# A change to a kernel

A Trainium2 kernel in raw Bass. Each change is traced through the code before it is run; then its result is given, and at the end why.

## The inputs

From the reference program:

~~~python
D_MODEL = 1024
BATCH = 1
SEQ = 256
DEPTH = 2
MEM_LEN = 256
HEAD_DIM = 128
A_HEADS = 8
B_HEADS = 8
A_WIDTH = A_HEADS * HEAD_DIM
B_WIDTH = B_HEADS * HEAD_DIM
EVEN_WIDTH = A_WIDTH + B_WIDTH
EVEN_IN = 3 * A_WIDTH + 3 * B_WIDTH + EVEN_WIDTH
C_WIDTH = D_MODEL
C_BLOCKS = 8
C_BLOCK_DIM = C_WIDTH // C_BLOCKS
CONV_WIDTH = 4
RG_C = 8.0
D_HEADS = 8
D_WIDTH = D_HEADS * HEAD_DIM
ODD_WIDTH = C_WIDTH + D_WIDTH
ODD_IN = C_WIDTH + 3 * D_WIDTH + ODD_WIDTH
HGRN_CHUNK = 32
RET_CHUNK = 64
MOBA_BLOCK = 256
MOBA_TOPK = 3
MOBA_QCHUNK = 16
ROPE_THETA = 500000.0
ROPE_DIM = HEAD_DIM // 4
RET_THETA = 10000.0
XA_HEADS = 4
XA_HEAD_DIM = 128
XA_WIDTH = XA_HEADS * XA_HEAD_DIM
N_EVEN = (DEPTH + 1) // 2
N_ODD = DEPTH // 2
EPS = 1e-6
kernel_name = 'hybrid_hgrn2_moba_rglru_retention'
~~~

The reference program's inputs, by name, type and shape:

~~~text
x: float32 [1, 256, 1024]
mem: float32 [1, 256, 1024]
positions: int32 [1, 256]
hgrn_lb_logits: float32 [3, 1024]
ev_norm: float32 [1, 1024]
ev_w_in: float32 [1, 1024, 8192]
ev_hgrn_gain: float32 [1, 1024]
ev_w_out: float32 [1, 2048, 1024]
od_norm: float32 [1, 1024]
od_w_in: float32 [1, 1024, 6144]
od_conv_w: float32 [1, 4, 1024]
od_conv_b: float32 [1, 1024]
od_rg_wa: float32 [1, 8, 128, 128]
od_rg_ba: float32 [1, 1024]
od_rg_wx: float32 [1, 8, 128, 128]
od_rg_bx: float32 [1, 1024]
od_rg_lambda: float32 [1, 1024]
od_ret_gain: float32 [1, 1024]
od_ret_bias: float32 [1, 1024]
od_w_out: float32 [1, 2048, 1024]
xa_norm: float32 [2, 1024]
xa_mem_norm: float32 [2, 1024]
xa_wq: float32 [2, 1024, 512]
xa_wkv: float32 [2, 1024, 1024]
xa_wo: float32 [2, 512, 1024]
final_norm: float32 [1024]
~~~

## The kernel

This version passes the check below. Parts that the changes do not touch are left out, as marked.

~~~python
from contextlib import ExitStack
import numpy as np
import concourse.bass as bass
from concourse import mybir
F32 = mybir.dt.float32
F32R = mybir.dt.float32r
I32 = mybir.dt.int32
ALU = mybir.AluOpType
ACT = mybir.ActivationFunctionType
AX_X = mybir.AxisListType.X
P = 128
S = 256
D = 1024
KC = D // P
T = S // P
# ... lines 16 to 28 left out
PARAM_ROWS = [("ev_norm", 8), ("hgrn_lb_logits", 24), ("ev_hgrn_gain", 8), ("od_norm", 8), ("od_conv_w", 32),
              ("od_conv_b", 8), ("od_rg_ba", 8), ("od_rg_bx", 8), ("od_rg_lambda", 8), ("od_ret_gain", 8),
              ("od_ret_bias", 8), ("xa_norm", 16), ("xa_mem_norm", 16)]
PARAM_AT, N_ROWS = {}, 0
for _name, _rows in PARAM_ROWS:
    PARAM_AT[_name] = N_ROWS
    N_ROWS += _rows
C_INV_RET, C_INV_MOBA, C_SIGN_RET, C_SIGN_MOBA, C_LOG_G, N_CONST = 0, 1, 2, 3, 4, 12
SLABS = []
for _g in range(2):
    SLABS += [("A", "f", "F", _g), ("A", "q", "F", _g), ("A", "i", "T", _g), ("A", "z", "F", _g)]
for _g in range(2):
    SLABS += [("B", "q", "F", _g), ("B", "k", "F", _g), ("B", "v", "T", _g), ("B", "z", "F", _g)]
SLABS += [("OUT0", (0, 0), "T", 0), ("OUT0", (0, 1), "T", 0), ("OUT0", (1, 0), "T", 0), ("OUT0", (1, 1), "T", 0)]
SLABS += [("XA0", "k", "F", 0), ("XA0", "q", "F", 0), ("XA0", "v", "T", 0), ("XA0", "o", "W", 0), ("XA1", "k", "F", 0)]
for _g in range(2):
    SLABS += [("C", "x", "F", _g), ("C", "z", "F", _g)]
for _g in range(2):
    SLABS += [("D", "q", "F", _g), ("D", "k", "F", _g), ("D", "v", "T", _g), ("D", "z", "F", _g)]
SLABS += [("OUT1", (0, 0), "T", 0), ("OUT1", (0, 1), "T", 0), ("OUT1", (1, 0), "T", 0), ("OUT1", (1, 1), "T", 0)]
SLABS += [("XA1", "v", "T", 0), ("XA1", "q", "F", 0), ("XA1", "o", "W", 0)]
NSLAB = len(SLABS)
def slab(stage, part, g=0):
    return [n for n, s in enumerate(SLABS) if s[0] == stage and s[1] == part and s[3] == g][0]
# ... lines 53 to 60 left out
def hybrid_trunk(nc, I, out):
    with ExitStack() as ctx:
        def sb(name, shape, dt=F32):
            return ctx.enter_context(nc.sbuf_tensor(name, shape, dt))
        def sem(name):
            return ctx.enter_context(nc.semaphore(name))
# ... lines 67 to 69 left out
        xT_hi = sb("xT_hi", [P, KC, S], F32R)
        xT_lo = sb("xT_lo", [P, KC, S], F32R)
        y_hi = sb("y_hi", [P, 2 * KC, S], F32R)
        y_lo = sb("y_lo", [P, 2 * KC, S], F32R)
        x_sb = sb("x_residual", [P, T, D])
        memT = sb("memT", [P, KC, S])
        W = sb("work", [P, 6, 1024])
        v_sb = sb("v_rows", [P, T, 512])
        zs = sb("z_silu", [P, 4, S])
        att = sb("att", [P, 4, S])
        kend_rows = sb("kend_rows", [P, T, 4, P])
        states = sb("states", [P, 4, NCH - 1, P])
        prm_rows = sb("prm_rows", [P, 2, P])
# ... lines 83 to 91 left out
        dist = sb("dist", [P, 3 * P])
        dmask = sb("dmask", [P, 4, 3 * P])
        trig = sb("trig", [P, 4, S])
# ... lines 95 to 100 stand in the diff
        rg_w = states_row[:, 0:2048].rearrange("p (m h c) -> p m h c", m=4, h=4)
# ... lines 102 to 108 stand in the diff
        w_landed = [sem(f"w_landed{i}") for i in range(2)]
        hi_ready = sem("hi_ready")
        lo_ready = sem("lo_ready")
# ... lines 112 to 118 stand in the diff
        pos_landed = sem("pos_landed")
        rg_landed = [sem(f"rg_landed{g}") for g in range(2)]
        fgain_landed = sem("fgain_landed")
# ... lines 122 to 133 left out
        sumsq = sem("sumsq")
# ... lines 135 to 137 left out
        turned = sem("turned")
# ... lines 139 to 186 left out
        root_ready = sem("root_ready")
        h_ready = sem("h_ready")
# ... lines 189 to 197 stand in the diff
            c = PARAM_AT[name] + k
            return prm[:, c:c + 1]
        def dram_slab(n):
            stage, part, kind, g = SLABS[n]
            if stage in ("A", "B"):
                col = {"A": "qfi", "B": "qkv"}[stage].find(part) * D + 3 * D * (stage == "B")
                if part == "z":
                    col = 6 * D + D * (stage == "B")
                return I["ev_w_in"][0][:, col + 512 * g:col + 512 * g + 512].rearrange("(k p) n -> p k n", p=P)
            if stage in ("C", "D"):
                col = {"x": 0, "q": D, "k": 2 * D, "v": 3 * D, "z": 4 * D + D * (stage == "D")}[part]
                return I["od_w_in"][0][:, col + 512 * g:col + 512 * g + 512].rearrange("(k p) n -> p k n", p=P)
            if stage in ("OUT0", "OUT1"):
                w = I["ev_w_out" if stage == "OUT0" else "od_w_out"][0]
                kh, c = part
                return w[D * kh:D * kh + D, 512 * c:512 * c + 512].rearrange("(k p) n -> p k n", p=P)
            layer = int(stage[2])
            if part == "q":
                return I["xa_wq"][layer].rearrange("(k p) n -> p k n", p=P)
            if part in "kv":
                c = 512 * (part == "v")
                return I["xa_wkv"][layer][:, c:c + 512].rearrange("(k p) n -> p k n", p=P)
            return I["xa_wo"][layer].rearrange("(k p) n -> p k n", p=P)
        def raw_quarter(n, q):
            kind = SLABS[n][2]
            r = raw[:, n % 2, :]
            if kind == "F":
                return r.rearrange("p (k c) -> p k c", k=KC)[:, :, P * q:P * q + P]
            if kind == "T":
                return r.rearrange("p (k c) -> p k c", k=KC)[:, 2 * q:2 * q + 2, :]
            return r.rearrange("p (k c) -> p k c", k=4)[:, 2 * (q % 2):2 * (q % 2) + 2,
                                                        512 * (q // 2):512 * (q // 2) + 512]
        def ring_quarter(ring, n, q):
            return ring[:, q, :].rearrange("p (k c) -> p k c", k=KC if SLABS[n][2] == "F" else 2)
# ... lines 232 to 235 left out
        def filled(eng, n, u, half=0):
            kind = SLABS[n][2]
            eng.wait_ge(quarter_used, 4 * n + (2 * u + 2 if kind == "F" else 2 * half + 2 if kind == "W" else 4))
# ... lines 239 to 243 left out
        @block.sync
        def _(sp):
# ... lines 246 to 251 stand in the diff
                if n >= 2:
                    sp.wait_ge(lo_ready, 4 * (n - 1))
                if n == slab("B", "z", 0):
                    sp.dma_start(mem_rows, I["mem"][0].rearrange("(t p) d -> p t d", p=P)).then_inc(mem_landed, 16)
                if n == slab("C", "x", 0):
                    for m, name in enumerate(("od_rg_wa", "od_rg_wx")):
                        for g in range(2):
                            sp.dma_start(rg_w[:, 2 * g + m], I[name][0][4 * g:4 * g + 4].rearrange(
# ... lines 260 to 271 stand in the diff
        @block.gpsimd
        def _(pool):
# ... lines 274 to 312 left out
            def chunk_ends(g):
                pool.wait_ge(b_ready, g + 1)
                bc = wview(2).rearrange("p (c s) -> p c s", s=HGRN_CHUNK)
                pool.tensor_tensor(wview(5).rearrange("p (c s) -> p c s", s=HGRN_CHUNK),
# ... lines 317 to 320 left out
                pool.tensor_tensor(wview(1), wview(1), wview(5), ALU.mult).then_inc(kend_ready, 1)
# ... lines 322 to 335 left out
            rg_products(1)
            for i in range(5, 8):
# ... lines 338 to 351 stand in the diff
                    return
                if q == 0:
                    act.wait_ge(w_landed[n % 2], 16 * (n // 2 + 1))
                if n >= 1:
                    act.wait_ge(quarter_used, 4 * (n - 1) + q + 1)
                act.activation(ring_quarter(w_hi, n, q), raw_quarter(n, q), ACT.Copy).then_inc(hi_ready, 1)
            def square_half(i, src, c):
                if i and c == 0:
                    act.wait_ge(inv_ready, i)
                for t in range(T):
                    act.drain()
                    last = act.activation(junk[:, 0:512], src[:, t, 512 * c:512 * c + 512], ACT.Square,
# ... lines 364 to 370 stand in the diff
                for k in range(KC):
                    if k % 2 == 0:
                        act.wait_ge(turned, j0 + k // 2 + 1)
                    act.activation(xT_hi[:, k, :], head[k // 2][:, S * (k % 2):S * (k % 2) + S], ACT.Copy,
                                   scale=param(gain, gk + k)).then_inc(xT_hi_ready, 1)
            def mn_high(layer):
                for k in range(KC):
                    act.activation(y_hi[:, k, :], memT[:, k, :], ACT.Copy,
                                   scale=param("xa_mem_norm", KC * layer + k)).then_inc(mn_hi_ready, 1)
# ... lines 380 to 389 left out
            def copy_bank(n, u, dst, s):
                filled(act, n, u)
                act.activation(dst, bank(n, u)[:], ACT.Copy).then_inc(s, 1)
                act.drain().then_inc(free_of(n, u), 1)
            def v_rows(n):
                for t in range(T):
                    copy_bank(n, t, v_sb[:, t, :], v_ready)
            def y_high(i):
                G = i % 4
                act.wait_ge(y_ready, i + 1)
                act.activation(y_hi[:, 4 * G:4 * G + 4, :], y_src(i), ACT.Copy).then_inc(y_hi_ready, 1)
# ... lines 401 to 415 stand in the diff
            act.activation(soft[:, 2, :], soft[:, 1, :], ACT.Exp, scale=-1.0).then_inc(soft_exp, 1)
            def squares_a(g):
                for u in range(2):
                    act.wait_ge(o_psum, 2 * g + u + 1)
                    act.activation(W[:, 5, 512 * u:512 * u + 512], head[u][:], ACT.Square).then_inc(o_square, 1)
            def rstd_a(g):
                for u in range(2):
                    act.wait_ge(ms_psum, 2 * g + u + 1)
                    act.activation(W[:, 5, 512 * u:512 * u + 512], head[2 + u][:], ACT.Ln, bias=st[:, 60:61])
                act.drain()
                act.activation(wview(5), wview(5), ACT.Exp, scale=-0.5).then_inc(o_rstd, 1)
            def stage_a(g):
                f, q, i, z = (slab("A", c, g) for c in "fqiz")
                ahead(f, 0)
                if g:
                    silu(slab("A", "z", 0))
# ... lines 432 to 452 left out
                act.activation(wview(0), wview(0), ACT.Ln).then_inc(lnf_ready, 1)
# ... lines 454 to 458 left out
                act.activation(wview(3), wview(2), ACT.Exp).then_inc(exps_ready, 1)
                act.activation(wview(0), wview(2), ACT.Exp, scale=-1.0).then_inc(exps_ready, 1)
                ahead(i, 1)
                act.wait_ge(bend_ready, g + 1)
                act.activation(wview(5), wview(5), ACT.Exp).then_inc(eend_ready, 1)
# ... lines 464 to 467 left out
                for u in range(2):
                    act.wait_ge(kend_turned, 2 * g + u + 1)
                    act.activation(kend_rows[:, u, :, :].rearrange("p h d -> p (h d)"), head[2 + u][:], ACT.Copy
# ... lines 471 to 474 left out
            def softmax_exp(i, h, moba):
                act.wait_ge(row_max, i)
                for t in range(T):
                    if moba:
                        pr = wview(2, 2)[:, 384 * h + 128 * t:384 * h + 128 + 256 * t]
                    else:
                        pr = wview(2, 2)[:, 512 * h + 256 * t:512 * h + 256 * t + 256]
                    c = 2 * h + t
                    src = pr if moba else head[h][:, 256 * t:256 * t + 256]
                    act.activation(pr, src, ACT.Exp, bias=st[:, 24 + c:25 + c], scale=SCALE,
                                   accum_out=st[:, 32 + c:33 + c]).then_inc(probs, 1)
            def stage_b(g):
                q, k, v, z = (slab("B", c, g) for c in "qkvz")
                ahead(q, 0)
                silu(slab("A", "z", 1) if g == 0 else slab("B", "z", 0))
# ... lines 490 to 503 left out
                else:
                    act.wait_ge(mem_landed, 16)
                    square_half(1, mem_rows, 0)
                    square_half(1, mem_rows, 1)
# ... lines 508 to 513 stand in the diff
                    y_high(1)
                ahead(v, 0)
                copy_bank(k, 1, W[:, 1, 512:1024], k_rows)
                ahead(v, 1)
                ahead(v, 2)
                if g:
                    for j in range(4):
                        act.wait_ge(turned, 4 + j + 1)
                        act.activation(memT[:, 2 * j:2 * j + 2, :], head[j][:].rearrange("p (k t) -> p k t", k=2),
                                       ACT.Copy).then_inc(memT_ready, 1)
# ... lines 524 to 533 left out
            def turned_probs(i, h, cols):
                act.wait_ge(probs_turned, i)
                act.activation(wview(4, 2)[:, cols * h:cols * h + cols], head[h][:, 0:cols], ACT.Copy
                               ).then_inc(probsT_ready, 1)
            def cross(layer):
                X = f"XA{layer}"
                nk, nq, nv, no = (slab(X, c) for c in "kqvo")
# ... lines 541 to 552 left out
                xT_high(1 + 2 * layer, 8 + 8 * layer, "xa_norm", KC * layer)
                ahead(nq, 0)
# ... lines 555 to 558 left out
                act.preload_act_table(ACT.Exp)
                def query(h):
                    act.wait_ge(quarter_used, 4 * nq + h + 1)
                    act.activation(blocks(0)[:, h, :], bank(nq, h % 2, h // 2)[:, 0:S], ACT.Copy).then_inc(q_rows, 1)
                    act.drain().then_inc(free_of(nq, h % 2, h // 2), 1)
                for h in range(4):
                    if h < 3:
                        ahead(nq, h + 1)
                    query(h)
# ... lines 568 to 574 stand in the diff
                softmax_exp(base + 8, 3, False)
                if layer == 0:
                    ahead(nxt, 2)
                    turned_probs(8 + 1, 0, 512)
                    turned_probs(8 + 2, 1, 512)
                    ahead(nxt, 3)
                    v_rows(nv)
                    turned_probs(8 + 3, 2, 512)
                    turned_probs(8 + 4, 3, 512)
# ... lines 584 to 594 stand in the diff
            def out_stage(name, layer, i):
                n = slab(name, (0, 0))
                ahead(n, 0)
                silu(slab("B" if layer == 0 else "D", "z", 1))
# ... lines 599 to 614 left out
                mn_high(layer)
# ... lines 616 to 620 left out
                square_half(i, x_sb, 0)
                ahead(n + 3, 2)
                ahead(n + 3, 3)
            def wo_stage(no, i, ahead_too):
# ... lines 625 to 630 stand in the diff
            stage_a(0)
            stage_a(1)
            stage_b(0)
            for h in range(4):
                turned_probs(h + 1, h, 384)
            stage_b(1)
            out_stage("OUT0", 0, 2)
# ... lines 638 to 645 stand in the diff
            ahead(n, 2)
            copy_bank(n, 0, kx[:, 0:2, :].rearrange("p h t -> p (h t)"), k_rows)
            ahead(n, 3)
            xT_high(2, 12, "od_norm", 0)
            def silu_of_c(g):
                silu(slab("C", "z", g))
# ... lines 652 to 659 left out
            def decays(g):
                act.preload_act_table(ACT.Exp)
                act.drain()
                act.wait_ge(soft_ready, 1)
                for h in range(4):
                    act.activation(blocks(5)[:, h, :], blocks(3)[:, h, :], ACT.Exp,
                                   scale=soft[:, 7, 4 * g + h:4 * g + h + 1])
            def tanhs(g):
                act.drain()
                for h in range(4):
                    last = act.activation(blocks(3)[:, h, :], blocks(3)[:, h, :], ACT.Tanh,
                                          scale=soft[:, 6, 4 * g + h:4 * g + h + 1])
                last.then_inc(decay_ready, 1)
            def root_c(g):
                act.wait_ge(one_minus, g + 1)
                act.activation(wview(3), wview(3), ACT.Sqrt).then_inc(root_ready, 1)
            def stage_c(g):
                cx, z = slab("C", "x", g), slab("C", "z", g)
                cxp = wview(0, 2)[:, 0:4 * (S + 3)].rearrange("p (h t) -> p h t", h=4)
                def rows(u):
                    filled(act, cx, u)
                    if g:
                        act.wait_ge(xf_ready, 2 * g)
                    act.activation(cxp[:, 2 * u:2 * u + 2, 3:S + 3], bank(cx, u)[:].rearrange("p (h t) -> p h t", h=2),
                                   ACT.Copy).then_inc(cx_ready, 1)
                    act.drain().then_inc(free_of(cx, u), 1)
                ahead(cx, 0)
# ... lines 687 to 689 left out
                else:
                    n = slab("XA1", "k")
                    copy_bank(n, 1, kx[:, 2:4, :].rearrange("p h t -> p (h t)"), k_rows)
                ahead(cx, 1)
                if g:
# ... lines 695 to 708 stand in the diff
                ahead(z, 3)
                gate(g, 0)
            def rstd_d(g):
                for u in range(2):
                    act.wait_ge(ms_psum, 4 + 2 * g + u + 1)
                    act.activation(W[:, 4, 512 * u:512 * u + 512], head[u][:], ACT.Ln, bias=st[:, 60:61])
                act.drain()
                act.activation(wview(4), wview(4), ACT.Exp, scale=-0.5).then_inc(o_rstd, 1)
            def dm(g, h):
# ... lines 718 to 720 left out
                act.activation(dmask[:, h, :], dist[:], ACT.Exp, scale=const[:, C_LOG_G + i:C_LOG_G + i + 1],
                               bias=st[:, 61:62]).then_inc(dmask_ready, 1)
            def stage_d(g):
                q, k, v, z = (slab("D", c, g) for c in "qkvz")
# ... lines 725 to 733 left out
                else:
                    silu(slab("D", "z", 0))
# ... lines 736 to 763 left out
                for u in range(2):
                    act.wait_ge(o_psum, 10 + 2 * g + u + 1)
                    act.activation(W[:, 4, 512 * u:512 * u + 512], head[u][:], ACT.Copy).then_inc(o_copied, 1)
                ahead(z, 3)
                for u in range(2):
                    act.wait_ge(cen_psum, 2 * g + u + 1)
                    act.activation(W[:, 5, 512 * u:512 * u + 512], head[2 + u][:], ACT.Square).then_inc(o_square, 1)
                act.preload_act_table_set("natural_log_exp_and_others")
            stage_c(0)
            stage_c(1)
            stage_d(0)
# ... lines 775 to 786 stand in the diff
                n, q = divmod(4 * n + q + 3, 4)
                if n >= NSLAB:
                    return
                dve.wait_ge(hi_ready, 4 * n + q + 1)
                dve.tensor_tensor(ring_quarter(w_lo, n, q), raw_quarter(n, q),
                                  ring_quarter(w_hi, n, q).bitcast(F32), ALU.subtract).then_inc(lo_ready, 1)
            def rstd(i):
                dve.wait_ge(sumsq, 2 * (i + 1))
                dve.tensor_tensor(st[:, 4:6], st[:, 0:2], st[:, 2:4], ALU.add)
                dve.drain()
                dve.tensor_scalar(st[:, 4:6], st[:, 4:6], 1.0 / D, EPS, ALU.mult, ALU.add)
                dve.drain()
                dve.reciprocal(st[:, 4:6], st[:, 4:6]).then_inc(inv_ready, 1)
                dve.wait_ge(rstd_ready, i + 1)
            def norm_rows(i, src, dst):
                rstd(i)
                for c in range(2):
                    for t in range(T):
                        last = dve.tensor_scalar(dst[:, t, 512 * c:512 * c + 512], src[:, t, 512 * c:512 * c + 512],
                                                 st[:, 6 + t:7 + t], None, ALU.mult)
                    last.then_inc(normed, 1)
            def xT_low(i, gain, gk):
                for k in range(KC):
                    dve.wait_ge(xT_hi_ready, KC * i + k - k % 2 + 2)
# ... lines 811 to 813 left out
            def mn_low(layer, use, ks):
                for k in ks:
                    dve.wait_ge(mn_hi_ready, KC * use + k + 1)
                    dve.scalar_tensor_tensor(out=y_lo[:, k, :], in0=memT[:, k, :],
                                             scalar=param("xa_mem_norm", KC * layer + k),
                                             in1=y_hi[:, k, :].bitcast(F32),
                                             op0=ALU.mult, op1=ALU.subtract).then_inc(mn_lo_ready, 1)
            def add_turn(n, c, half=0):
                for t in range(T):
                    filled(dve, n, t, half)
                    dve.tensor_tensor(x_sb[:, t, 512 * c:512 * c + 512], bank(n, t, half)[:],
                                      x_sb[:, t, 512 * c:512 * c + 512], ALU.add).then_inc(x_added, 1)
                dve.drain().then_inc(free_of(n, 0, half), 1)
# ... lines 827 to 837 stand in the diff
            dve.drain()
            dve.tensor_tensor(lbp[:, 3, :], lbp[:, 3, :], lg[:, 2, :], ALU.max)
# ... lines 840 to 843 left out
            lam = prm[:, PARAM_AT["od_rg_lambda"]:PARAM_AT["od_rg_lambda"] + KC]
# ... lines 845 to 857 left out
            def angles():
                pos = W[:, 3, S:2 * S]
                ang = trig
                kk = wview(4).rearrange("p (a t) -> p a t", a=4)[:, 0:2, :]
# ... lines 862 to 936 left out
            def stage_a(g):
                f, q, i, z = (slab("A", c, g) for c in "fqiz")
# ... lines 939 to 950 left out
                dve.tensor_scalar(wview(1), wview(0), -1.0, 1.0, ALU.mult, ALU.add).then_inc(f_ready, 1)
# ... lines 952 to 961 left out
                dve.tensor_tensor_scan(wview(2), scan_mask[:], wview(0), 0.0, ALU.mult, ALU.add).then_inc(b_ready, 1)
# ... lines 963 to 965 left out
                dve.tensor_tensor(wview(0), wview(1), wview(0), ALU.mult).then_inc(kinv_ready, 1)
# ... lines 967 to 977 left out
                for h in range(4):
                    dve.wait_ge(att_psum, 2 * g + h // 2 + 1)
                    for t in range(T):
# ... lines 981 to 1006 left out
            def softmax_max(i, h, moba):
                dve.wait_ge(scores, i)
                if moba:
                    for t in range(T):
                        c = 2 * h + t
                        a, b = 128 * t, 128 + 256 * t
                        sc = wview(2, 2)[:, 384 * h + a:384 * h + b]
                        dve.tensor_tensor_reduce(out=sc, in0=head[h][:, a:b], in1=causal[:, a:b], scale=1.0,
                                                 scalar=3 * NEG, op0=ALU.add, op1=ALU.max,
                                                 accum_out=st[:, 16 + c:17 + c])
                else:
                    dve.tensor_reduce(st[:, 16 + 2 * h:18 + 2 * h], head[h][:].rearrange("p (t k) -> p t k", t=2),
                                      AX_X, ALU.max)
                dve.drain()
                dve.tensor_scalar(st[:, 24 + 2 * h:26 + 2 * h], st[:, 16 + 2 * h:18 + 2 * h], -SCALE, None, ALU.mult
                                  ).then_inc(row_max, 2)
            def softmax_norm(i, h, moba):
                dve.wait_ge(probs, i)
                dve.reciprocal(st[:, 40 + 2 * h:42 + 2 * h], st[:, 32 + 2 * h:34 + 2 * h])
                dve.drain()
                for t in range(T):
                    c = 40 + 2 * h + t
                    pr = (wview(2, 2)[:, 384 * h + 128 * t:384 * h + 128 + 256 * t] if moba else
                          wview(2, 2)[:, 512 * h + 256 * t:512 * h + 256 * t + 256])
                    last = dve.tensor_scalar(pr, pr, st[:, c:c + 1], None, ALU.mult)
# ... lines 1032 to 1039 left out
            def stage_b(g):
                q, k, v, z = (slab("B", c, g) for c in "qkvz")
# ... lines 1042 to 1047 left out
                if g:
                    gated_b(0)
                ahead(k, 0)
# ... lines 1051 to 1061 stand in the diff
                ahead(v, 2)
                ahead(v, 3)
                ahead(z, 0)
# ... lines 1065 to 1078 left out
            def cross(layer):
                X = f"XA{layer}"
                nk, nq, nv, no = (slab(X, c) for c in "kqvo")
# ... lines 1082 to 1085 left out
                norm_rows(2 + 2 * layer, x_sb, W[:, 0:2, :])
                for q in range(1, 4):
                    ahead(first, q)
                xT_low(1 + 2 * layer, "xa_norm", KC * layer)
                ahead(nq, 0)
                ahead(nq, 1)
                ahead(nq, 2)
                softmax_max(8 + 4 * layer + 1, 0, False)
# ... lines 1094 to 1100 stand in the diff
                if layer == 0:
                    ahead(nq + 1, 1)
                softmax_norm(base + 6, 2, False)
                softmax_norm(base + 8, 3, False)
# ... lines 1105 to 1110 stand in the diff
                    dve.tensor_tensor(y_lo[:, KC + 2 * u:KC + 2 * u + 2, :],
                                      head[u][:].rearrange("p (h t) -> p h t", h=2),
                                      y_hi[:, KC + 2 * u:KC + 2 * u + 2, :].bitcast(F32), ALU.subtract
                                      ).then_inc(y_lo_ready, 1)
            def out_stage(name, layer, use):
                n = slab(name, (0, 0))
# ... lines 1117 to 1127 left out
                mn_low(layer, use, range(0, 4))
                ahead(n + 2, 1)
                mn_low(layer, use, range(4, 8))
# ... lines 1131 to 1140 left out
            stage_b(1)
            out_stage("OUT0", 0, 0)
            cross(0)
# ... lines 1144 to 1152 stand in the diff
            for q in range(1, 4):
                ahead(n, q)
            xT_low(2, "od_norm", 0)
            def conv(g, u):
                cxp = wview(0, 2)[:, 0:4 * (S + 3)].rearrange("p (h t) -> p h t", h=4)
                xf = y_src(4 + g)
                dve.wait_ge(cx_ready, 2 * g + u + 1)
                dve.drain()
                for h in (2 * u, 2 * u + 1):
                    dve.tensor_scalar(xf[:, h, :], cxp[:, h, 0:S], param("od_conv_w", 4 * g + h),
                                      param("od_conv_b", 4 * g + h), ALU.mult, ALU.add)
                for j in range(1, 4):
                    dve.drain()
                    for h in (2 * u, 2 * u + 1):
                        last = dve.scalar_tensor_tensor(out=xf[:, h, :], in0=cxp[:, h, j:j + S],
                                                        scalar=param("od_conv_w", KC * j + 4 * g + h),
                                                        in1=xf[:, h, :], op0=ALU.mult, op1=ALU.add)
                last.then_inc(xf_ready, 1)
# ... lines 1171 to 1175 left out
            def gated_c(g):
                row = wview(2) if g == 0 else v_sb[:, :, :].rearrange("p t c -> p (t c)")
                dve.wait_ge(root_ready, g + 1)
                dve.tensor_tensor(wview(4), wview(4), wview(3), ALU.mult)
                dve.drain()
                dve.tensor_tensor_scan(row, wview(5), wview(4), 0.0, ALU.mult, ALU.add)
# ... lines 1182 to 1184 left out
            def stage_c(g):
                cx, z = slab("C", "x", g), slab("C", "z", g)
                if g == 0:
                    cxp = wview(0, 2)[:, 0:4 * (S + 3)].rearrange("p (h t) -> p h t", h=4)
                    dve.memset(cxp[:, :, 0:3], 0.0)
                ahead(cx, 0)
                ahead(cx, 1)
# ... lines 1192 to 1202 stand in the diff
                ahead(z, 3)
            def rope_full(n, u, w, done):
                filled(dve, n, u)
                src = bank(n, u)[:].rearrange("p (h t) -> p h t", h=2)
# ... lines 1207 to 1209 left out
                for a, b in ((0, 64), (64, 0)):
                    dve.tensor_tensor(tmp[a:a + 64], src[b:b + 64], trig[b:b + 64, 1:2, :].broadcast_to([64, 2, S]),
                                      ALU.mult)
                dve.tensor_tensor(dst, src, trig[:, 0:1, :].broadcast_to([P, 2, S]), ALU.mult)
# ... lines 1214 to 1236 left out
            def stage_d(g):
                q, k, v, z = (slab("D", c, g) for c in "qkvz")
# ... lines 1239 to 1260 left out
                decayed(g, (0, 1))
                ahead(z, 0)
# ... lines 1263 to 1268 stand in the diff
            stage_d(1)
# ... lines 1270 to 1283 stand in the diff
                pe.wait_ge(hi_ready, 4 * n + q + 1)
                pe.wait_ge(lo_ready, 4 * n + q + 1)
# ... lines 1286 to 1289 left out
            def quarter_f(n, q, x_hi=xT_hi, x_lo=xT_lo, norm=None, four_banks=False):
# ... lines 1291 to 1300 left out
                for k in range(KC):
                    if norm is not None:
                        pe.wait_ge(xT_lo_ready, KC * norm + k + 1)
                    pe.matmul(dst, wh[:, k, :], x_hi[:, k, :], start=(k == 0), stop=False)
                    pe.matmul(dst, wh[:, k, :], x_lo[:, k, :], start=False, stop=False)
                    last = pe.matmul(dst, wl[:, k, :], x_hi[:, k, :], start=False, stop=(k == KC - 1))
                last.then_inc(quarter_used, 1)
            def quarter_t(n, q, x_hi, x_lo, k0, half=0, start=True, stop=True):
                first = start and (q % 2 == 0 if SLABS[n][2] == "W" else q == 0)
                final = stop and (q % 2 == 1 if SLABS[n][2] == "W" else q == 3)
                if first:
                    for t in range(T):
# ... lines 1313 to 1315 left out
                for t in range(T):
                    dst = bank(n, t, half)[:]
                    tok = slice(P * t, P * t + P)
# ... lines 1319 to 1322 left out
                last.then_inc(quarter_used, 1)
            def slab_f(n, qs=range(4), x=(xT_hi, xT_lo), norm=None):
                for q in qs:
                    quarter_f(n, q, x[0], x[1], norm=norm if q == 0 else None)
# ... lines 1327 to 1329 left out
            def turn_rows(src, norm):
                for k in range(KC):
                    if k % 4 == 0:
                        pe.wait_ge(normed, 2 * norm + k // 4 + 1)
                    for t in range(T):
                        last = pe.transpose(head[k // 2][:, S * (k % 2) + P * t:S * (k % 2) + P * t + P],
                                            src[:, t, P * k:P * k + P], ident[:])
# ... lines 1337 to 1347 stand in the diff
                    for c in range(NCH - 1):
                        t, j = divmod(c, 4)
                        r = slice(HGRN_CHUNK * j, HGRN_CHUNK * j + HGRN_CHUNK)
# ... lines 1351 to 1353 left out
            def out_a(g):
                pe.wait_ge(state_ready, 4 * g + 4)
                for h in range(4):
                    dst = head[h // 2][:, S * (h % 2):S * (h % 2) + S]
                    for t in range(T):
# ... lines 1359 to 1371 left out
            def stage_a(g):
                f, q, i, z = (slab("A", c, g) for c in "fqiz")
                slab_f(f, [0, 1, 2], norm=0 if g == 0 else None)
                if g:
                    out_a(0)
                slab_f(f, [3])
                if g:
                    mean_square_a(0)
                slab_f(q)
# ... lines 1381 to 1385 left out
                for h in range(4):
                    for t in range(T):
# ... lines 1388 to 1393 left out
                for t in range(T):
# ... lines 1395 to 1398 left out
                slab_f(z, [0, 1])
# ... lines 1400 to 1403 left out
                slab_f(z, [2, 3])
                pe.wait_ge(state_ready, 4 * g + 2)
                own_states(g, 2)
            def values_out(h, spans):
                dst = head[h // 2][:, S * (h % 2):S * (h % 2) + S]
                for j, (t, a, w, src) in enumerate(spans):
                    last = pe.matmul(dst[:, a:a + w], v_sb[:, t, P * h:P * h + P], src, start=(j == 0),
                                     stop=(j == len(spans) - 1), skip_group_check=True)
                return last
            def turn_probs_b(g):
                for h in range(4):
                    pe.wait_ge(probs_norm, 4 * g + h + 1)
                    for c in range(3):
                        last = pe.transpose(head[h][:, P * c:P * c + P],
                                            wview(2, 2)[:, 384 * h + P * c:384 * h + P * c + P], ident[:])
                    last.then_inc(probs_turned, 1)
            def out_b(g):
                pe.wait_ge(v_ready, 4 + 2 * g + 2)
                pe.wait_ge(probsT_ready, 4 * g + 4)
                for h in range(4):
                    pt = wview(4, 2)[:, 384 * h:384 * h + 384]
# ... lines 1425 to 1427 left out
            def stage_b(g):
                q, k, v, z = (slab("B", c, g) for c in "qkvz")
                if g == 0:
                    slab_f(q, [0, 1, 2])
                    out_a(1)
                    slab_f(q, [3])
                    mean_square_a(1)
                    slab_f(k)
                    slab_t(v)
                else:
                    slab_f(q, [0])
                    turn_probs_b(0)
                    slab_f(q, [1, 2])
                    out_b(0)
                    slab_f(q, [3])
                    slab_f(k)
                    slab_t(v, [0])
                    pe.wait_ge(y_ready, 3)
                    turn_rows(mem_rows, 1)
# ... lines 1447 to 1456 left out
                slab_f(z)
            def out_proj(name, layer):
                n = slab(name, (0, 0))
# ... lines 1460 to 1472 left out
                slab_t(n + 2, x=(y_hi, y_lo), k0=KC, start=False)
                slab_t(n + 3, x=(y_hi, y_lo), k0=KC, start=False)
            def cross(layer):
                X = f"XA{layer}"
                nk, nq, nv, no = (slab(X, c) for c in "kqvo")
                pe.wait_ge(mn_lo_ready, KC * (2 * layer + 1))
                if layer == 0:
                    slab_f(nk, x=(y_hi, y_lo))
# ... lines 1481 to 1483 left out
                turn_rows(W[:, 0:2, :], 2 + 2 * layer)
                def score(h):
# ... lines 1486 to 1488 left out
                    for t in range(T):
# ... lines 1490 to 1492 left out
                def turn_probs(h):
                    pe.wait_ge(probs_norm, 8 + 4 * layer + h + 1)
                    for t in range(T):
                        for kt in range(T):
                            last = pe.transpose(head[h][:, S * kt + P * t:S * kt + P * t + P],
                                                wview(2, 2)[:, 512 * h + S * t + P * kt:512 * h + S * t + P * kt + P],
                                                ident[:])
                    last.then_inc(probs_turned, 1)
                for q in range(4):
                    quarter_f(nq, q, norm=i if q == 0 else None, four_banks=True)
# ... lines 1503 to 1516 left out
                for h in range(4):
                    pe.wait_ge(probsT_ready, 8 + 4 * layer + max(h + 1, 2))
                    pt = wview(4, 2)[:, 512 * h:512 * h + 512]
# ... lines 1520 to 1522 left out
                for q in range(4):
                    if q < 2:
                        pe.wait_ge(y_lo_ready, (5 if layer == 0 else 11) + q)
                    quarter_t(no, q, y_hi, y_lo, KC + 2 * (q % 2), half=q // 2)
# ... lines 1527 to 1532 left out
            pe.wait_ge(mn_lo_ready, 2 * KC)
            slab_f(slab("XA1", "k"), x=(y_hi, y_lo))
            turn_rows(W[:, 0:2, :], 3)
# ... lines 1536 to 1542 left out
                                         y_src(4 + g)[:, h, :], start=True, stop=True)
                        if h % 2:
                            last.then_inc(gates_psum, 1)
# ... lines 1546 to 1556 stand in the diff
                    pe.matmul(head[u][:], avg[:], W[:, 5, 512 * u:512 * u + 512], start=True, stop=True
                              ).then_inc(ms_psum, 1)
            def stage_d(g):
                q, k, v, z = (slab("D", c, g) for c in "qkvz")
                slab_f(q, [0])
                if g:
                    mean_square_d(0)
                slab_f(q, [1, 2, 3])
                slab_f(k)
# ... lines 1566 to 1576 left out
                slab_f(z, [0, 1])
# ... lines 1578 to 1583 left out
                slab_f(z, [2])
# ... lines 1585 to 1588 left out
                slab_f(z, [3])
# ... lines 1590 to 1609 left out
def kernel(**inputs):
# ... lines 1611 to 1618 left out
    for name, a in given.items():
        arrays[f"in_{name}_dram"] = a
        aps[name] = nc.dram_tensor(f"in_{name}_dram", a.shape, _mybir.dt.from_np(a.dtype), kind="ExternalInput").ap()
# ... lines 1622 to 1625 left out
~~~

## The check

Each version is built for the chip and then run in the instruction-level simulator with its race detector on. The run must end, and the outputs must be finite and agree with the reference within bounds. A version can fail by a data race, a semaphore race, a deadlock, NaN or inf, wrong values, a read of memory that it has not written, or a refusal by the build. The simulator fills memory that was never written with NaN and refuses most reads of bytes that still belong to an earlier tile.

## Change 1, to the kernel above

~~~diff
--- before.py
+++ after.py
@@ -95,6 +95,8 @@
         lbp = sb("lbp", [P, 6, KC])
         soft = sb("soft", [P, 8, KC])
         st = sb("stats", [P, 64])
+        def wview(i, n=1):
+            return W[:, i:i + n, :].rearrange("p a b -> p (a b)")
         states_row = states[:, :, :, :].rearrange("p a b c -> p (a b c)")
         kend_row = kend_rows[:, :, :, :].rearrange("p a b c -> p (a b c)")
         mem_rows = states_row[:, 0:2048].rearrange("p (t d) -> p t d", t=T)
@@ -102,7 +104,7 @@
         am = states_row[:, 0:1536].rearrange("p (h c) -> p h c", h=4)
         junk = kend_row
         rope_tmp = kend_row.rearrange("p (h t) -> p h t", h=4)
-        fgain = kend_row
+        fgain = wview(1)
         kx = scan_mask[:, :].rearrange("p (h t) -> p h t", h=4)
         proj = [ctx.enter_context(nc.psum_tensor(f"proj{i}", [P, 512], F32)) for i in range(4)]
         head = [ctx.enter_context(nc.psum_tensor(f"head{i}", [P, 512], F32)) for i in range(4)]
@@ -112,7 +114,6 @@
         quarter_used = sem("quarter_used")
         bank_free = [sem(f"bank_free{i}") for i in range(4)]
         x_landed = [sem(f"x_landed{t}") for t in range(T)]
-        junk_done = sem("junk_done")
         a_squared = sem("a_squared")
         mem_landed = sem("mem_landed")
         prm_landed = sem("prm_landed")
@@ -189,9 +190,9 @@
         dmask_ready = sem("dmask_ready")
         o_copied = sem("o_copied")
         cen_psum = sem("cen_psum")
+        gained = sem("gained")
         fin_ready = sem("fin_ready")
-        def wview(i, n=1):
-            return W[:, i:i + n, :].rearrange("p a b -> p (a b)")
+        fin_act = sem("fin_act")
         def blocks(i):
             return W[:, i, :].rearrange("p (h t) -> p h t", h=4)
         def param(name, k):
@@ -246,6 +247,15 @@
             for t in range(T):
                 sp.dma_start(x_sb[:, t, :], I["x"][0][P * t:P * t + P, :]).then_inc(x_landed[t], 16)
             for n in range(NSLAB):
+                if n == 1:
+                    for name, rows in PARAM_ROWS:
+                        src = I[name]
+                        src = (src.rearrange("(k p) -> k p", p=P) if len(src.shape) == 1 else
+                               src.rearrange("a (k p) -> (a k) p", p=P) if len(src.shape) == 2 else
+                               src.rearrange("a b (k p) -> (a b k) p", p=P))
+                        r = PARAM_AT[name]
+                        t = r // P
+                        sp.dma_start(prm_rows[r - P * t:r - P * t + rows, t, :], src).then_inc(prm_landed, 16)
                 if n == 2:
                     sp.dma_start(const[:], I["shape_constants"]).then_inc(pos_landed, 16)
                     sp.dma_start(W[:, 3, 0:S].bitcast(I32), I["positions"].broadcast_to([P, S])).then_inc(pos_landed, 16)
@@ -260,12 +270,12 @@
                                 "h i j -> i h j")).then_inc(rg_landed[g], 16)
                 sp.dma_start(raw[:, n % 2, :].rearrange("p (k c) -> p k c", k=4 if SLABS[n][2] == "W" else KC),
                              dram_slab(n)).then_inc(w_landed[n % 2], 16)
-            sp.wait_ge(junk_done, 1)
+            sp.wait_ge(turned, 4 * 5)
             sp.dma_start(fgain, I["final_norm"].rearrange("(a d) -> a d", a=1).broadcast_to([P, D])
                          ).then_inc(fgain_landed, 16)
             for c in range(2):
                 for t in range(T):
-                    sp.wait_ge(fin_ready, 2 * c + t + 1)
+                    sp.wait_ge(fin_act if t else fin_ready, c + 1)
                     sp.dma_start(out[0][P * t:P * t + P, 512 * c:512 * c + 512], x_sb[:, t, 512 * c:512 * c + 512]
                                  ).then_inc(out_landed, 16)
             sp.wait_ge(out_landed, 16 * 4)
@@ -338,14 +348,6 @@
                 y_low(i)
         @block.scalar
         def _(act):
-            for name, rows in PARAM_ROWS:
-                src = I[name]
-                src = (src.rearrange("(k p) -> k p", p=P) if len(src.shape) == 1 else
-                       src.rearrange("a (k p) -> (a k) p", p=P) if len(src.shape) == 2 else
-                       src.rearrange("a b (k p) -> (a b k) p", p=P))
-                r = PARAM_AT[name]
-                t = r // P
-                act.dma_start(prm_rows[r - P * t:r - P * t + rows, t, :], src).then_inc(prm_landed, 16)
             def ahead(n, q):
                 n, q = divmod(4 * n + q + 3, 4)
                 if n >= NSLAB:
@@ -364,7 +366,6 @@
                                           accum_out=st[:, 2 * c + t:2 * c + t + 1])
                 last.then_inc(sumsq, 1)
             def root(i):
-                act.preload_act_table(ACT.Sqrt)
                 act.wait_ge(inv_ready, i + 1)
                 act.activation(st[:, 6:8], st[:, 4:6], ACT.Sqrt).then_inc(rstd_ready, 1)
             def xT_high(i, j0, gain, gk):
@@ -401,15 +402,16 @@
             act.preload_act_table(ACT.Sqrt)
             for t in range(T):
                 act.wait_ge(x_landed[t], 16)
-            square_half(0, x_sb, 0)
-            square_half(0, x_sb, 1)
+                act.drain()
+                act.activation(junk[:], x_sb[:, t, :], ACT.Square, accum_out=st[:, t:t + 1]).then_inc(sumsq, 1)
             root(0)
+            ahead(-1, 1)
             act.wait_ge(prm_turned, 1)
             act.activation(prm[:], proj[0][:, 0:N_ROWS], ACT.Copy).then_inc(prm_ready, 1)
             act.drain()
             xT_high(0, 0, "ev_norm", 0)
-            for q in range(3):
-                ahead(-1, 1 + q)
+            ahead(-1, 2)
+            ahead(-1, 3)
             act.wait_ge(lb_max, 1)
             act.activation(lbp[:, 0:3, :], lbp[:, 0:3, :], ACT.Exp).then_inc(lb_exp, 1)
             act.wait_ge(soft_abs, 1)
@@ -508,6 +510,7 @@
                 ahead(k, 2)
                 copy_bank(k, 0, W[:, 1, 0:512], k_rows)
                 if g:
+                    act.preload_act_table(ACT.Sqrt)
                     root(1)
                 ahead(k, 3)
                 if g == 0:
@@ -568,7 +571,8 @@
                     if h >= 2:
                         softmax_exp(base + 2 * h - 2, h - 2, False)
                 nxt = nq + 1
-                ahead(nxt, 0)
+                if layer == 0:
+                    ahead(nxt, 0)
                 softmax_exp(base + 6, 2, False)
                 if layer == 0:
                     ahead(nxt, 1)
@@ -584,11 +588,13 @@
                 else:
                     for h in range(4):
                         turned_probs(12 + h + 1, h, 512)
+                    ahead(nxt, 0)
                 for u in range(2):
                     act.wait_ge(o_psum, 8 + 2 * layer + (4 if layer else 0) + u + 1)
                     act.activation(y_hi[:, KC + 2 * u:KC + 2 * u + 2, :], head[u][:].rearrange("p (h t) -> p h t", h=2),
                                    ACT.Copy).then_inc(y_hi_ready, 1)
             def norm_high(i):
+                act.preload_act_table(ACT.Sqrt)
                 act.wait_ge(x_added, 4 * (i - 1))
                 square_half(i, x_sb, 1)
                 root(i)
@@ -625,6 +631,8 @@
                 for q in range(4):
                     if ahead_too:
                         ahead(no, q)
+                    if ahead_too and q == 1:
+                        mn_high(1)
                     if q == 3:
                         act.wait_ge(x_added, 4 * (i - 1) - 2)
                         square_half(i, x_sb, 0)
@@ -638,8 +646,6 @@
             cross(0)
             wo_stage(slab("XA0", "o"), 3, True)
             n = slab("XA1", "k")
-            act.wait_ge(quarter_used, 4 * (slab("XA0", "v") + 1))
-            mn_high(1)
             ahead(n, 0)
             norm_high(3)
             ahead(n, 1)
@@ -695,14 +701,14 @@
                     decays(0)
                 ahead(cx, 2)
                 rows(0)
+                ahead(cx, 3)
+                rows(1)
                 if g:
                     tanhs(0)
-                ahead(cx, 3)
                 ahead(z, 0)
-                rows(1)
+                ahead(z, 1)
                 if g:
                     root_c(0)
-                ahead(z, 1)
                 ahead(z, 2)
                 if g:
                     y_high(4)
@@ -775,12 +781,17 @@
             stage_d(1)
             out_stage("OUT1", 1, 4)
             cross(1)
+            act.preload_act_table(ACT.Sqrt)
             act.wait_ge(x_added, 14)
             square_half(5, x_sb, 0)
             act.wait_ge(x_added, 16)
             square_half(5, x_sb, 1)
-            act.drain().then_inc(junk_done, 1)
             root(5)
+            act.wait_ge(gained, 2)
+            act.drain()
+            for c in range(2):
+                act.activation(x_sb[:, 1, 512 * c:512 * c + 512], W[:, 3, 512 * c:512 * c + 512], ACT.Copy,
+                               scale=st[:, 7:8]).then_inc(fin_act, 1)
         @block.vector
         def _(dve):
             def ahead(n, q):
@@ -827,11 +838,13 @@
                 dve.nop().then_inc(free_of(n, 1, half), 1)
             dve.memset(st[:, 60:61], EPS)
             dve.memset(st[:, 61:62], float(np.log(SCALE)))
+            dve.memset(st[:, 2:4], 0.0)
             norm_rows(0, x_sb, W[:, 0:2, :])
+            ahead(-1, 1)
             dve.wait_ge(prm_ready, 1)
             xT_low(0, "ev_norm", 0)
-            for q in range(3):
-                ahead(-1, 1 + q)
+            ahead(-1, 2)
+            ahead(-1, 3)
             lg = prm[:, PARAM_AT["hgrn_lb_logits"]:PARAM_AT["hgrn_lb_logits"] + 3 * KC].rearrange(
                 "p (j k) -> p j k", j=3)
             dve.tensor_tensor(lbp[:, 3, :], lg[:, 0, :], lg[:, 1, :], ALU.max)
@@ -1051,11 +1064,11 @@
                 ahead(k, 1)
                 if g == 0:
                     gated_a(1)
+                ahead(k, 2)
                 rope_moba(0, q_rows, q_ready, 2 * g + 2)
-                ahead(k, 2)
+                ahead(k, 3)
                 if g:
                     norm_rows(1, mem_rows, mem_rows)
-                ahead(k, 3)
                 ahead(v, 0)
                 ahead(v, 1)
                 rope_moba(1, k_rows, k_ready, 2 * g + 2)
@@ -1094,7 +1107,8 @@
                 ahead(nq, 3)
                 softmax_max(8 + 4 * layer + 2, 1, False)
                 softmax_norm(base + 2, 0, False)
-                ahead(nq + 1, 0)
+                if layer == 0:
+                    ahead(nq + 1, 0)
                 softmax_max(8 + 4 * layer + 3, 2, False)
                 softmax_norm(base + 4, 1, False)
                 softmax_max(8 + 4 * layer + 4, 3, False)
@@ -1105,6 +1119,8 @@
                 if layer == 0:
                     ahead(nq + 1, 2)
                     ahead(nq + 1, 3)
+                else:
+                    ahead(nq + 1, 0)
                 for u in range(2):
                     i = (4 if layer == 0 else 10) + u + 1
                     dve.wait_ge(y_hi_ready, i)
@@ -1144,9 +1160,10 @@
             no, n = slab("XA0", "o"), slab("XA1", "k")
             for q in range(4):
                 ahead(no, q)
+                if q == 1:
+                    mn_low(1, 1, range(KC))
                 if q == 2:
                     add_turn(no, 0, 0)
-            mn_low(1, 1, range(KC))
             add_turn(no, 1, 1)
             ahead(n, 0)
             norm_rows(3, x_sb, W[:, 0:2, :])
@@ -1192,11 +1209,11 @@
                 ahead(cx, 2)
                 conv(g, 0)
                 ahead(cx, 3)
+                ahead(z, 0)
+                conv(g, 1)
+                ahead(z, 1)
                 if g:
                     one_minus_a2(0)
-                ahead(z, 0)
-                ahead(z, 1)
-                conv(g, 1)
                 ahead(z, 2)
                 if g:
                     gated_c(0)
@@ -1263,6 +1280,12 @@
                 decayed(g, (2, 3))
                 for j in range(1, 4):
                     ahead(z, j)
+            def times_gain(c):
+                for t in (1, 0):
+                    last = dve.tensor_tensor(W[:, 2 + t, 512 * c:512 * c + 512], x_sb[:, t, 512 * c:512 * c + 512],
+                                             fgain[:, 512 * c:512 * c + 512], ALU.mult)
+                    if t:
+                        last.then_inc(gained, 1)
             stage_c(0)
             stage_c(1)
             stage_d(0)
@@ -1270,14 +1293,14 @@
             out_stage("OUT1", 1, 2)
             cross(1)
             add_turn(slab("XA1", "o"), 0, 0)
+            dve.wait_ge(fgain_landed, 16)
+            times_gain(0)
             add_turn(slab("XA1", "o"), 1, 1)
+            times_gain(1)
             rstd(5)
-            dve.wait_ge(fgain_landed, 16)
             for c in range(2):
-                for t in range(T):
-                    part = slice(512 * c, 512 * c + 512)
-                    dve.scalar_tensor_tensor(out=x_sb[:, t, part], in0=x_sb[:, t, part], scalar=st[:, 6 + t:7 + t],
-                                             in1=fgain[:, part], op0=ALU.mult, op1=ALU.mult).then_inc(fin_ready, 1)
+                part = slice(512 * c, 512 * c + 512)
+                dve.tensor_scalar(x_sb[:, 0, part], W[:, 2, part], st[:, 6:7], None, ALU.mult).then_inc(fin_ready, 1)
         @block.tensor
         def _(pe):
             def split_ready(n, q):
@@ -1337,11 +1360,11 @@
                     if k % 2:
                         last.then_inc(turned, 1)
             pe.wait_ge(masks_ready, 1)
-            turn_rows(W[:, 0:2, :], 0)
             pe.wait_ge(prm_landed, 16 * len(PARAM_ROWS))
             pe.transpose(proj[0][:, 0:P], prm_rows[:, 0, :], ident[:])
             pe.transpose(proj[0][:, P:N_ROWS], prm_rows[0:N_ROWS - P, 1, :], ident[0:N_ROWS - P, 0:N_ROWS - P]
                          ).then_inc(prm_turned, 1)
+            turn_rows(W[:, 0:2, :], 0)
             pe.wait_ge(prm_ready, 1)
             def own_states(g, h0):
                 for h in (h0, h0 + 1):
@@ -1546,11 +1569,10 @@
             def stage_c(g):
                 cx, z = slab("C", "x", g), slab("C", "z", g)
                 slab_f(cx, norm=2 if g == 0 else None)
-                slab_f(z, [0, 1, 2])
+                slab_f(z)
                 if g:
                     pe.wait_ge(igate_ready, g)
                 gates(g)
-                slab_f(z, [3])
             def mean_square_d(g):
                 for u in range(2):
                     pe.wait_ge(o_square, 4 + 2 * g + u + 1)
~~~

### Trace

1. Hunks in order.
- `wview` moves up; `fgain` becomes `wview(1)` instead of `kend_row`.
- `junk_done` goes; `gained` and `fin_act` are new.
- SP takes the 13 `prm_rows` DMAs at `n == 1`. It waits `turned >= 20` before `fgain`, and `fin_act`/`fin_ready` before the stores.
- ACT loses the parameter DMAs. `root` loses its Sqrt preload, which moves to call sites.
- The first squares run over whole rows (`st[:, t]`), and the first `ahead` calls are spread out.
- ACT `stage_b` gains a preload before `root(1)`.
- ACT `cross`: `ahead(nxt, 0)` moves later for layer 1. `mn_high(1)` moves into `wo_stage`, and its wait is removed.
- ACT `stage_c` is reordered; the ending adds two scaled copies into `x_sb[:, 1]`.
- DVE gains `memset(st[:, 2:4])`. `stage_b` moves `ahead(k, 2)` and `ahead(k, 3)` earlier. `cross`, `mn_low` and `stage_c` move; `times_gain` is new.
- PE turns the parameters before the rows; `slab_f(z)` is whole in `stage_c`.

2. Parameters. SP issues 13 DMAs, each adding 16 to `prm_landed`; PE waits `16 * len(PARAM_ROWS)` = 208. Nothing on SP blocks before `n == 1`. PE then sets `prm_turned`, and ACT copies `proj[0]` to `prm`. `xT_high(0)` waits for `turned`, which PE produces next without needing `prm_ready`. No cycle arises here.

3. First `ahead` calls. `divmod(4 * n + q + 3, 4)` gives (0,0), (0,1), (0,2) for `ahead(-1, 1..3)` on both engines. ACT produces (0,0) before `prm_turned`; DVE consumes it after `norm_rows(0)`, whose `rstd_ready` comes from ACT's `root(0)`, ahead of ACT's `ahead(-1, 1)`. The order agrees.

4. First sums. ACT writes `st[:, 0]` and `st[:, 1]`, each with `.then_inc(sumsq, 1)`, so DVE's wait for 2 is met by both. Columns 2 and 3 are zeroed by `dve.memset(st[:, 2:4], 0.0)`. Is that write ordered before `dve.tensor_tensor(st[:, 4:6], st[:, 0:2], st[:, 2:4], ALU.add)`? Between them stands only `dve.wait_ge(sumsq, 2)`, and ACT's increments do not depend on DVE. No `dve.drain()` appears, although `rstd` drains between its own dependent operations. The Trainium skill's VectorE page says that a same-engine read after write is not made safe by program order. This is a candidate race. In time, the memset of two columns is followed by a wait that lasts for a DMA and two long squares, so a wrong value is improbable; only an ordering check would object.

5. `stage_b`, g = 1, on DVE after the change: `ahead(k, 1)`, `ahead(k, 2)`, `rope_moba(0, ...)`, `ahead(k, 3)`, and only then `if g: norm_rows(1, mem_rows, mem_rows)`. On ACT: `ahead(k, 2)`, `copy_bank(k, 0, ...)`, `if g:` preload and `root(1)`, then `ahead(k, 3)`. Do these orders still fit?
- DVE `ahead(k, 3)`: `divmod(4k + 6, 4)` = (k+1, 2), so it waits `hi_ready >= 4(k+1) + 3`.
- `hi_ready` rises by one per ACT `ahead`, in quarter order. ACT `ahead(k, 2)` is quarter (k+1, 1) and brings it to 4(k+1) + 2. The missing increment is ACT's own `ahead(k, 3)`.
- ACT reaches that only after `root(1)`, which runs `act.wait_ge(inv_ready, i + 1)`, that is 2.
- `inv_ready` rises at `dve.reciprocal(...).then_inc(inv_ready, 1)` in `rstd`. `norm_rows(0)` made it 1; `norm_rows(1)` would make it 2, and stands behind DVE's blocked wait.

6. Numbers for step 5. Slabs 0 to 7 are A and 8 to 15 are B: ("B","k",1) is slab 13. DVE waits for `hi_ready` of 4*14 + 3 = 59; ACT stops with 58. `inv_ready` is 1 and ACT needs 2. Could another printed line supply either? ACT's later call `ahead(v, 0)` is quarter (14, 3), so quarter (14, 2) belongs to `ahead(k, 3)` alone. `square_half(1, mem_rows, 0)` waits `inv_ready >= 1`, consistent with exactly one `rstd` before it. Before the change, `norm_rows(1)` stood ahead of DVE's `ahead(k, 3)`, so `root(1)` could pass. For g = 0 neither `root(1)` nor `norm_rows(1)` runs and the order holds. For g = 1 ACT and DVE wait for each other on every schedule.

7. Moved `ahead(k, 2)`: quarter (14, 1) on ACT precedes `copy_bank(k, 0)` and `root(1)`. DVE consumes it before `rope_moba(0)`. ACT's call waits on `quarter_used`, which needs PE at slab 13; whether PE needs `rope_moba(0)` by then lies partly in omitted lines and is not decided here.

8. `mn_high(1)` lost `quarter_used >= 4 * (slab("XA0", "v") + 1)`. ACT's `ahead(no, 1)` just before it is quarter (no+1, 0) and waits `quarter_used >= 4 * no + 1`. Since `no` = v + 1, that exceeds the removed threshold. `mn_low` follows DVE's own `ahead(no, 1)`, which waits for ACT's `hi_ready` and so inherits it. The old reads of `y_hi` and `y_lo` columns 0 to 7 are finished; slab o reads from `KC` up.

9. `cross(1)`: `nxt` is the last slab, so `ahead(nxt, 0)` is its quarter 3. ACT does it after the four `turned_probs`, DVE after its four `softmax_norm` calls. `probs_norm` leads to `probs_turned` without it. The two orders match.

10. Ending. `turned >= 20` counts five `turn_rows` of four increments, the fifth being norm 4. PE has then read `W[:, 1]`, where `fgain` lies, for the last time if `cross(1)` turns from it, as `turn_rows(W[:, 0:2, :], 2 + 2 * layer)` shows. `times_gain` writes `W[:, 2]` and `W[:, 3]`, where `wview(2, 2)` held the probabilities; `add_turn` on the o slab follows PE's turn of those. The second `tensor_scalar` operand comes after the drains of `rstd(5)`. ACT waits `gained >= 2` and drains before reading `st[:, 7:8]`. SP waits `c + 1` on each store semaphore, incremented once per c.

11. Stage C: ACT and DVE both run `ahead(cx, 3)`, rows/conv 1, `ahead(z, 0)`, `ahead(z, 1)`, with `tanhs` before `one_minus_a2` and `root_c` after `ahead(z, 1)`. DVE's `ahead(z, 1)` precedes `one_minus_a2(0)`, which ACT's `root_c(0)` awaits after its own `ahead(z, 1)`. That order is consistent.

12. Two findings remain. The undrained memset is met earlier in the program, but it counts only if the detector demands a drain across that long wait. The cycle in `stage_b(1)` between `hi_ready` 59 and `inv_ready` 2 holds on every schedule and is independent of any such rule. The forecast is a hang there, with a reported race on `st[:, 2:4]` as the alternative.

Verdict before the run: it deadlocks (chance of passing: 3 in 100).

### Result

The version failed with a data race.

~~~text
RaceCondition: Single-core race (core 0)
READ(stats) without proper synchronization with prior op WRITE(stats) which is DVE instruction #3, but this READ is only synchronized with DVE instructions through #0.
Prior Instruction I-1242 : DVE Memset out=[dt.float32@stats_set+2:[[64, 128], [1, 2]]] mode=Const constant=0 
Current Instruction I-1244 : DVE TensorTensor wait:S[sumsq]>=2 out=[dt.float32@stats_set+4:[[64, 128], [1, 2]]] in=[dt.float32@stats_set:[[64, 128], [1, 2]], dt.float32@stats_set+2:[[64, 128], [1, 2]]] op=AluOpType.add 
~~~

## Trying a fix

Step 4 found it: I-1242 is `dve.memset(st[:, 2:4], 0.0)` and I-1244 is the add in `rstd(0)`; `sumsq` >= 2 covers only ACT, leaving DVE at #0. A drain after the memset orders the pair. Steps 5 and 6 hold too, so `norm_rows(1)` goes back ahead of DVE's `ahead(k, 3)`.

~~~diff
--- before.py
+++ after.py
@@ -840,4 +840,5 @@
             dve.memset(st[:, 61:62], float(np.log(SCALE)))
             dve.memset(st[:, 2:4], 0.0)
+            dve.drain()
             norm_rows(0, x_sb, W[:, 0:2, :])
             ahead(-1, 1)
@@ -1067,7 +1068,7 @@
                 ahead(k, 2)
                 rope_moba(0, q_rows, q_ready, 2 * g + 2)
+                if g:
+                    norm_rows(1, mem_rows, mem_rows)
                 ahead(k, 3)
-                if g:
-                    norm_rows(1, mem_rows, mem_rows)
                 ahead(v, 0)
                 ahead(v, 1)
~~~

The drain completes the memset before the add reads columns 2 and 3. With `norm_rows(1)` first, `inv_ready` reaches 2, ACT passes `root(1)` and its `ahead(k, 3)` supplies the 59th `hi_ready`. No semaphore count or space changes. The remaining risk is a further race or cycle in the moved stage C, `mn_high` or ending lines, where left-out lines decide; the printed orders agree, so a pass is more likely than not. Chance of passing: 77 in 100.

The patched version passed the check.

The pass confirms both hunks together: the reported race is gone and the run ends. It does not show which hunk prevented a hang, since neither ran alone; the hang rests on the code. The patched version was not run on a chip. Both hunks cure by order the code needs. DVE's `ahead(k, 3)` again stands behind `norm_rows(1)`; moving ACT's `ahead(k, 3)` ahead of `root(1)` would break the same cycle by the printed lines, but it was not run.

## Why change 1 failed

Before the change, ACT's half-row squares filled all four columns of `st`, and the wait on `sumsq` ordered those writes before the sum. The Trainium skill's VectorE page gives the deciding rule: program order on that engine does not make a read after a write safe.

Chip harm is unclear. The page measured stale reads between consecutive operations; here the wait covers an input load and two squares, so the memset has very likely landed, by timing rather than by ordering.

The trace in hindsight. Step 4 quoted the right pair and rule, then set them aside with "only an ordering check would object". The race detector is such a check, and the drains in `rstd` show what it demands. Step 12 repeated the error with "counts only if the detector demands a drain", although the read comes in `norm_rows(0)`, long before `stage_b(1)`, and is unordered on every schedule. So the verdict named the hang, which stands later, and left the race as the alternative.

The hang of steps 5 and 6 recounts correctly, but no run reached it.

Step 11 misreads the order on DVE: after the change DVE runs `ahead(z, 0)` before `conv(g, 1)`, while ACT runs `rows(1)` before its `ahead(z, 0)`. The orders still fit, since ACT's `rows(1)` does not wait for DVE's `conv(g, 1)` of the same g.

To carry over. When a change moves the writing of some columns from another engine to the reading engine itself, check that a drain, or a wait on that write or on something ordered after it, stands before the read; the old semaphore covers only the old writer. A long wait in between is timing, not order.
